# A change to a kernel

A Trainium2 kernel in Tile for eight cores. Each change is traced through the code before it is run; then its result is given, and at the end why.

## The inputs

From the reference program:

~~~python
D_MODEL = 1024
BATCH = 1
SEQ = 512
DEPTH = 2
CTX_LEN = 256
GRID_W = 64
HEAD_DIM = 64
D_MIX = D_MODEL
NA_HEADS = D_MIX // (4 * HEAD_DIM)
NA_WIDTH = NA_HEADS * HEAD_DIM
CONV_CH = D_MIX // 4
WA_HEADS = D_MIX // (2 * HEAD_DIM)
WA_KV_HEADS = WA_HEADS // 4
WA_QW = WA_HEADS * HEAD_DIM
WA_KVW = WA_KV_HEADS * HEAD_DIM
NA_WIN_ROWS = 8
NA_WIN_COLS = 16
CONV_WIDTH = 3
WA_WINDOW = 128
WA_BLOCK = 128
FFN_DIM = 4 * D_MODEL
ROPE_BASE = 10000.0
EPS = 1e-6
NEG_INF = -1e30
IN_SPLITS = (NA_WIDTH, NA_WIDTH, NA_WIDTH, CONV_CH, CONV_CH, CONV_CH, WA_QW, WA_KVW, WA_KVW)
IN_OFF = tuple(int(v) for v in np.cumsum((0,) + IN_SPLITS))
IN_WIDTH = IN_OFF[-1]
kernel_name = "hymba_natten_shortconv_swa_prefix_dit"
_drawn_inputs = setup_float32
def setup_float32(seed: int = 0) -> dict:
    key = jax.random.key(0)
    ks = jax.random.split(key, 21)
    f32 = jnp.float32
    def nrm(k, shape, s):
        return jax.random.normal(k, shape, f32) * s
    return {
        "x": nrm(ks[0], (BATCH, SEQ, D_MODEL), 1.0),
        "c": nrm(ks[1], (BATCH, D_MODEL), 1.0),
        "ctx": nrm(ks[2], (BATCH, CTX_LEN, D_MODEL), 1.0),
        "c_ctx": nrm(ks[3], (D_MODEL,), 1.0),
        "w_mod": nrm(ks[4], (DEPTH, D_MODEL, 6 * D_MODEL), 0.5 * D_MODEL ** -0.5),
        "b_mod": nrm(ks[5], (DEPTH, 6 * D_MODEL), 0.02),
        "g_norm1": 1.0 + nrm(ks[6], (DEPTH, D_MODEL), 0.02),
        "g_norm2": 1.0 + nrm(ks[7], (DEPTH, D_MODEL), 0.02),
        "w_in": nrm(ks[8], (DEPTH, D_MODEL, IN_WIDTH), D_MODEL ** -0.5),
        "na_q_gain": 1.0 + nrm(ks[9], (DEPTH, HEAD_DIM), 0.02),
        "na_k_gain": 1.0 + nrm(ks[10], (DEPTH, HEAD_DIM), 0.02),
        "na_rpb": nrm(ks[11], (DEPTH, NA_HEADS, 2 * NA_WIN_ROWS - 1, 2 * NA_WIN_COLS - 1), 0.1),
        "conv_w": nrm(ks[12], (DEPTH, CONV_WIDTH, CONV_CH), CONV_WIDTH ** -0.5),
        "conv_bias": nrm(ks[13], (DEPTH, CONV_CH), 0.02),
        "wa_q_gain": 1.0 + nrm(ks[14], (DEPTH, HEAD_DIM), 0.02),
        "wa_k_gain": 1.0 + nrm(ks[15], (DEPTH, HEAD_DIM), 0.02),
        "wa_sink": nrm(ks[16], (DEPTH, WA_HEADS), 0.5),
        "g_out": 1.0 + nrm(ks[17], (DEPTH, D_MIX), 0.02),
        "w_o": nrm(ks[18], (DEPTH, D_MIX, D_MODEL), D_MIX ** -0.5),
        "w_fc1": nrm(ks[19], (DEPTH, D_MODEL, FFN_DIM), D_MODEL ** -0.5),
        "w_fc2": nrm(ks[20], (DEPTH, FFN_DIM, D_MODEL), FFN_DIM ** -0.5),
    }
def setup_float32(seed=0):
    import zlib
    import numpy as np
    out = dict(_drawn_inputs(seed))
    spreads = {}
    factors = {'g_norm1': 6.416,
     'g_norm2': 4.627,
     'na_q_gain': 8.0,
     'na_k_gain': 8.0,
     'na_rpb': 8.0,
     'conv_bias': 64.0,
     'wa_q_gain': 8.0,
     'wa_k_gain': 8.0,
     'wa_sink': 8.0,
     'g_out': 6.621}
    for name, (base, spread) in spreads.items():
        noise = np.random.default_rng([zlib.crc32(name.encode()), seed]).standard_normal(out[name].shape)
        drawn = base * np.exp(spread * noise) if base else spread * noise
        out[name] = __import__('jax').numpy.asarray(drawn.astype(out[name].dtype))
    for name, factor in factors.items():
        out[name] = (out[name] * factor).astype(out[name].dtype)
    return out
def setup_inputs():
    return {k: jnp.asarray(v).astype(jnp.bfloat16) for k, v in setup_float32(0).items()}
~~~

## The kernel

This version passes the check below. Parts that the changes do not touch are left out, as marked.

~~~python
import numpy as np
import ml_dtypes
import concourse.bass as bass
from concourse import mybir
A = mybir.AluOpType
AF = mybir.ActivationFunctionType
BF = mybir.dt.bfloat16
F32 = mybir.dt.float32
HF = mybir.dt.float16
FR = mybir.dt.float32r
ALL = ("core_a", "core_b", "hbm")
J4 = ("core_a", "core_b")
GROUPS = [list(range(8))]
EPS = 1e-6
NEG = -1e30
T0 = 32
def input_shard_spec():
    return {
        "x": (None, None, ALL),
        "ctx": (None, None, ALL),
        "c": (None, ALL),
        "c_ctx": (ALL,),
# ... lines 23 to 33 left out
def _tables():
# ... lines 35 to 46 left out
    sq = np.zeros((128, 3, 128), np.float32)
# ... lines 48 to 81 left out
    return rope, sq, wm, nm, eh, sel, ind
def run(g):
    for _ in g:
        pass
def chain(*gs):
    for g in gs:
        yield from g
def pipe(gs):
    live = []
    gs = list(gs)
    while gs or live:
        if gs:
            live.insert(0, gs.pop(0))
        for g in list(live):
            try:
                next(g)
            except StopIteration:
                live.remove(g)
        yield
def wait(n):
    for _ in range(n):
        yield
def turns(*gs):
    for g in gs:
        next(g, None)
        yield
class Steps:
    def __init__(self, g):
        self.g = g
    def __iter__(self):
        return self
    def __next__(self):
        return next(self.g)
def weave(main, fill, every, drain=True):
    n = 0
    for _ in main:
        n += 1
        if n % every == 0:
            next(fill, None)
        yield
    if drain:
        yield from fill
def kernel(tc, ins, outs):
    nc = tc.nc
    out = outs[0]
    rope_np, sq_np, wm_np, nm_np, eh_np, sel_np, ind_np = _tables()
    bf = lambda a: np.ascontiguousarray(a).astype(ml_dtypes.bfloat16)
    hf = lambda a: np.ascontiguousarray(a).astype(np.float16)
    cn = np.zeros((128, 584), np.uint16)
    cn[:, 0:384] = hf(sq_np.reshape(128, 384)).view(np.uint16)
# ... lines 132 to 148 left out
    with ExitStack() as es:
        W = es.enter_context(tc.sbuf_pool(name="weights", bufs=1))
        C = es.enter_context(tc.sbuf_pool(name="consts", bufs=1))
        K = es.enter_context(tc.sbuf_pool(name="keep", bufs=1))
        T = es.enter_context(tc.sbuf_pool(name="tmp", bufs=2))
        PS = es.enter_context(tc.psum_pool(name="ps", bufs=1))
        def b1(name="b1"):
            return PS.tile([128, 512], F32, name=name, tag="b1", bufs=4)
        def b2(name="b2"):
            return PS.tile([128, 1024], F32, name=name, tag="b2", bufs=2)
        def warm(n):
            d = b1("warm")
            for _ in range(n):
                nc.tensor.matmul(d[:], lhsT=identb, rhs=cs[:, 0:512], start=True, stop=True)
        ET = mybir.EngineType
        es.enter_context(tc.manual_schedule(engines={ET.PE, ET.SP, ET.Pool, ET.DVE, ET.Activation}))
        dma = nc.sync.dma_start
        cs = C.tile([128, 584], BF, name="cs")
        xin = T.tile([128, 6, 128], BF, name="xin", tag="P", bufs=3)
        v1 = C.tile([16, 128], BF, name="v1")
        v2 = C.tile([20, 128], BF, name="v2")
        nc.gpsimd.memset(v2[:], 0.0)
        adma = nc.scalar.dma_start
        dma(out=xin[:, 2:6], in_=ins["x"][0].rearrange("(t p) c -> p t c", p=128))
# ... lines 173 to 175 left out
        rpb_in = C.tile([22, 31], BF, name="rpb_in")
# ... lines 177 to 179 left out
        v0 = C.tile([2, 128], BF, name="v0")
# ... lines 181 to 186 left out
        wmod = [W.tile([128, 6, 8, 128], BF, name="wmod", tag="wmod") for l in range(2)]
        def load_mod(l, m0, m1):
            dma(out=wmod[l][:, m0:m1].rearrange("p m r c -> p (m r c)"), in_=ins["w_mod"][l][:, 1024 * m0:1024 * m1])
        def fence(ap):
            scr = T.tile([1, 4], ap.dtype, name="scr", tag="scr" + str(ap.dtype), bufs=4)
            dma(out=scr[0:1, 0:1], in_=ap)
        load_mod(0, 0, 2)
        pid_g = nc.gpsimd.partition_id()
        gdma = nc.gpsimd.dma_start
        gdma(out=v1[0:12], in_=ins["b_mod"].rearrange("l (m c) -> (l m) c", m=6)[:, bass.ds(pid_g * 128, 128)])
        gdma(out=v1[12:14], in_=ins["g_norm1"][:, :])
        gdma(out=v1[14:16], in_=ins["g_norm2"][:, :])
        win = [W.tile([128, 8, 10, 64], BF, name=f"win{l}") for l in range(2)]
        wo = [W.tile([128, 4, 2, 128], BF, name=f"wo{l}") for l in range(2)]
        w1 = [W.tile([128, 8, 512], BF, name=f"w1{l}") for l in range(2)]
        w2 = [W.tile([128, 4, 1024], BF, name=f"w2{l}") for l in range(2)]
        def load_win(l, part):
            src = ins["w_in"][l].rearrange("(k p) c -> p k c", p=128)
            na = lambda b, dst: dma(out=win[l][:, :, dst], in_=src[:, :, bass.ds(j_s * 64 + 256 * b, 64)])
            if part == 0:
                dma(out=win[l][:, :, 0], in_=src[:, :, bass.ds(g_s * 64 + 2048, 64)])
                na(1, 1)
                dma(out=win[l][:, :, 4:6].rearrange("p k a c -> p k (a c)"), in_=src[:, :, bass.ds(j_s * 128 + 1536, 128)])
            else:
                na(4, 6)
                na(0, 7)
                na(5, 8)
                na(3, 9)
                na(2, 2)
                dma(out=win[l][:, :, 3], in_=src[:, :, bass.ds(g_s * 64 + 2176, 64)])
        def load_wo(l):
            s = ins["w_o"][l]
            dma(out=wo[l][:, :, 0], in_=s[512:1024].rearrange("(j p) c -> p j c", p=128))
            dma(out=wo[l][64:128, :, 1], in_=s[0:256].rearrange("(j p) c -> p j c", p=64))
            dma(out=wo[l][0:64, :, 1], in_=s[256:512].rearrange("(j p) c -> p j c", p=64))
        def load_ffn(l):
            dma(out=w1[l][:], in_=ins["w_fc1"][l].rearrange("(k p) c -> p k c", p=128))
            dma(out=w2[l][:], in_=ins["w_fc2"][l].rearrange("(k p) c -> p k c", p=128))
        gdma(out=v2[4:6, 0:64], in_=ins["wa_q_gain"][:, :])
        gdma(out=v2[4:6, 64:128], in_=ins["wa_q_gain"][:, :])
        gdma(out=v2[6:8, 64:128], in_=ins["na_k_gain"][:, :])
        gdma(out=v2[6:8, 0:64], in_=ins["wa_k_gain"][:, :])
        gdma(out=v2[8:10, 64:128], in_=ins["na_q_gain"][:, :])
        dma(out=v2[10:16, 0:64], in_=ins["conv_w"].rearrange("l t c -> (l t) c"))
        dma(out=v2[16:18, 0:64], in_=ins["conv_bias"][:, :])
        dma(out=v2[0:2], in_=ins["g_out"][:, bass.ds(j_s * 128 + 512, 128)])
        dma(out=v2[18:20, 0:64], in_=ins["g_out"][:, bass.ds(j_s * 128 + 576, 64)])
        dma(out=v2[2:4, 64:128], in_=ins["g_out"][:, bass.ds(j_s * 64, 64)])
        dma(out=v2[2:4, 0:64], in_=ins["g_out"][:, bass.ds(j_s * 64 + 256, 64)])
        rk = C.tile([128, 2, 512], HF, name="rk")
        rq = C.tile([128, 2, 256], HF, name="rq")
        wm = C.tile([128, 2, 640], BF, name="wm")
        sink_b = C.tile([128, 4], BF, name="sink_b")
        sel_f = T.tile([24, 4, 128], F32, name="sel_f", tag="ms", bufs=2)
        ident, rot, hmean = sqc[:, 0, :], sqc[:, 1, :], sqc[:, 2, :]
        identb = C.tile([128, 128], BF, name="identb")
        nc.vector.tensor_copy(identb[:], ident)
        identb = identb[:]
        offs = C.tile([128, 2], F32, name="offs")
        nc.vector.tensor_copy(offs[:], cs[:, 582:584])
        hmean = C.tile([128, 128], BF, name="hmeanb")
        nc.vector.tensor_copy(hmean[:], sqc[:, 2, :])
        eps_t = C.tile([128, 1], F32, name="eps_t")
        nc.vector.memset(eps_t[:], EPS)
        eps2_t = C.tile([128, 1], F32, name="eps2_t")
        nc.vector.memset(eps2_t[:], EPS * EPS)
        o8e = C.tile([8, 128], FR, name="o8e")
        nc.vector.memset(o8e[:].bitcast(F32), EPS / 1024)
        o8 = C.tile([8, 128], FR, name="o8")
        nc.vector.memset(o8[:].bitcast(F32), 1.0 / 1024)
        ones = C.tile([128, 1], BF, name="ones")
        nc.vector.memset(ones[:], 1.0)
        xT = [K.tile([128, 256], F32, name=f"xT{c}") for c in range(3)]
        for c in range(3):
            pt = PS.tile([128, 512], F32, name="b1", tag="b1", bufs=4)
            ptb = pt[:].bitcast(BF)
            for t in range(2):
                nc.tensor.transpose(ptb[:, t * 128:(t + 1) * 128], xin[:, 2 * c + t], identb)
            nc.vector.tensor_copy(xT[c][:], ptb[:, 0:256])
        pw0 = b1("warm")
        nc.tensor.matmul(pw0[:, 0:2], lhsT=identb, rhs=cs[:, bass.ds(t128, 2)], start=True, stop=True)
        nc.tensor.matmul(pw0[:, 2:4], lhsT=identb, rhs=cs[:, bass.ds(t256, 2)], start=True, stop=True)
        hc = [K.tile([128, 8, 320], HF, name="hc")] * 2
        hx = [K.tile([128, 8, 576], HF, name="hx")] * 2
        ox = [K.tile([128, 8, 512], BF, name="ox")] * 2
        h2b = [K.tile([128, 8, 256], BF, name=f"h2_{c}") for c in range(3)]
        yab = [K.tile([128, 8, 256], BF, name=f"ya_{c}") for c in range(3)]
        oc = yab[0]
        sgh = K.tile([8, 768], FR, name="sgh")
        sgzb = [sgh[:, 256 * c:256 * c + 256] for c in range(3)]
        sgox = K.tile([24, 256], FR, name="sgox")
        sgoc = sgox[:, 0:128]
        mgb = {n: K.tile([128, 8, 2 * n], F32, name=f"mg{n}") for n in (2, 4, 6)}
        s2gb = [K.tile([128, 8, 4], HF, name=f"s2g{l}") for l in range(2)]
# ... lines 281 to 283 left out
        def gather(dst, src, pattern):
            recv = next(sems)
            kw = {"rearrange": pattern} if "S" in pattern.split("->")[0] else {"repeat": pattern}
            inc = cc.remote_dma_broadcast_einops(dst, src, remote_sem=recv, **kw)
            cc.wait_inc(recv, inc, acquire=[dst])
        def square(c):
            sq = T.tile([128, 256], BF, name="sq", tag="sq")
            nc.scalar.activation(sq[:], xT[c][:], AF.Square)
            return sq
        def sums(sq, st):
            ps = b1()
            nc.tensor.matmul(ps[0:1, 0:256], lhsT=ones[:], rhs=sq[:], start=True, stop=True)
            nc.vector.tensor_copy(st, ps[0:1, 0:256])
        def send_stats(chunks, sg):
            n = len(chunks)
            st = T.tile([1, 256], FR, name="st") if n == 1 else T.tile([1, 768], FR, name="st3", tag="ms", bufs=2)
            for i, c in enumerate(chunks):
                sums(square(c), st[:, i * 256:(i + 1) * 256])
            gather(sg, st[:, 0:256 * n], "R p f -> S (R p) f")
            return sg
        def log_ms(sg, i):
            ps = b1()
            nc.tensor.matmul(ps[:, 0:256], lhsT=o8[:], rhs=sg[:, i * 256:(i + 1) * 256], start=True, stop=True)
            r = T.tile([128, 256], F32, name="ln_x", tag="rs_h", bufs=3)
            nc.scalar.activation(r[:], ps[:, 0:256], AF.Ln, bias=eps_t[:])
            return r
        def stats_rs(sg, n):
            res = []
            for i in range(n):
                r = log_ms(sg, i)
                rs = T.tile([128, 256], F32, name="rs_x", tag="rs_h", bufs=3)
                nc.scalar.activation(rs[:], r[:], AF.Exp, scale=-0.5)
                res.append(rs)
            return res
        pv = b1()
        pvb = pv[:].bitcast(BF)
        nc.tensor.transpose(pvb[:, 0:2], v0[:], identb[0:2, 0:2])
        cT = C.tile([128, 2], F32, name="cT")
        nc.vector.tensor_copy(cT[:], pvb[:, 0:2])
        cm = C.tile([128, 2], F32, name="cm")
# ... lines 324 to 327 left out
        silu = C.tile([128, 2], HF, name="silu")
# ... lines 329 to 332 left out
        vT1 = C.tile([128, 16], F32, name="vT1")
        nc.vector.tensor_copy(vT1[:], pvb[:, 0:16])
        mod = [C.tile([128, 6, 2], F32, name=f"mod{l}") for l in range(2)]
        amp = [C.tile([128, 2, 2], F32, name=f"amp{l}") for l in range(2)]
        def modulate(l, lo, hi):
            n = hi - lo
            ps = b1()
            for r in range(8):
                for m in range(n):
                    o = 2 * (r * n + m)
                    nc.tensor.matmul(ps[:, o:o + 2], lhsT=wmod[l][:, lo + m, r], rhs=silu[:], start=True, stop=True)
            yield
            mp = T.tile([128, 8, 12], F32, name="mp", bufs=1)
            nc.vector.tensor_copy(mp[:, :, 0:2 * n], ps[:, 0:16 * n].rearrange("p (r f) -> p r f", r=8))
            mg = mgb[n]
            gather(mg[:], mp[:, :, 0:2 * n], "R p S f -> S p R f")
            yield
            sm = T.tile([128, 6, 2], F32, name="msum")
            nc.vector.tensor_reduce(sm[:, 0:n].rearrange("p m c -> p (m c)"), mg[:].rearrange("p r f -> p f r"), axis=mybir.AxisListType.X, op=A.add)
            nc.vector.tensor_tensor(mod[l][:, lo:hi], sm[:, 0:n], vT1[:, 6 * l + lo:6 * l + hi].unsqueeze(2).to_broadcast([128, n, 2]), A.add)
            for i in range(2):
                if lo <= 3 * i + 1 < hi:
                    nc.vector.tensor_scalar(amp[l][:, i], mod[l][:, 3 * i + 1], 1.0, vT1[:, 12 + 2 * i + l:13 + 2 * i + l], A.add, A.mult)
            if hi == 6:
                s2 = T.tile([128, 2, 2], HF, name="s2")
                nc.vector.tensor_copy(s2[:, 0], mod[l][:, 3])
                nc.vector.tensor_copy(s2[:, 1], mod[l][:, 0])
                gather(s2gb[l][:], s2[:].rearrange("p a b -> p (a b)"), "R p f -> S p R f")
            yield
        def cond(c):
            return 1 if c == 0 else 0
        def make_h(l, c, rs):
            t = T.tile([128, 256], F32, name="hpre", tag="rt1")
            k = cond(c)
            nc.vector.scalar_tensor_tensor(t[:], xT[c][:], amp[l][:, 0, k:k + 1], rs[:], A.mult, A.mult)
            h = T.tile([128, 256], HF, name="hown", bufs=3)
            nc.vector.tensor_scalar(h[:], t[:], mod[l][:, 0, k:k + 1], None, A.add)
            return h
        sg0 = send_stats([1, 2, 0], sgh[:])
        m0 = modulate(0, 0, 2)
        next(m0)
        next(m0)
        nbias = C.tile([128, 2, 2, 768], BF, name="nbias")
        prp = b1()
        prpb = prp[:].bitcast(BF)
        nc.tensor.transpose(prpb[0:31, 0:22], rpb_in[:], identb[0:22, 0:22])
        rpbT = C.tile([128, 22], BF, name="rpbT")
        nc.vector.memset(rpbT[:], 0.0)
        nc.vector.tensor_copy(rpbT[0:31], prpb[0:31, 0:22])
        tz = T.tile([128, 2, 12, 64], BF, name="tz", tag="ms", bufs=2)
        tzp = [b2("tz"), b2("tz")]
        def tz_mm(g):
            ps = tzp[g // 2][:, 512 * (g % 2):512 * (g % 2) + 352]
            nc.tensor.matmul(ps, lhsT=identb, rhs=nm[:, 16 * g:16 * g + 16].unsqueeze(2).to_broadcast([128, 16, 22]), start=True, stop=False)
            for kk in range(16):
                kc = 16 * g + kk
                for a in range(2):
                    nc.tensor.matmul(ps[64 * a:64 * a + 64, kk * 22:kk * 22 + 22], lhsT=eh[:, 63 - kc:127 - kc], rhs=rpbT[:], start=False, stop=(kk == 15))
        def tz_add(g):
            ps = tzp[g // 2][:, 512 * (g % 2):512 * (g % 2) + 352]
            for a in range(2):
                h_ = slice(64 * a, 64 * a + 64)
                dst, src = tz[h_, :, a:a + 11, 16 * g:16 * g + 16], ps[h_, :].rearrange("p (k l s) -> p l s k", k=16, l=2)
                if g != 2:
                    nc.scalar.copy(dst, src)
                else:
                    nc.vector.tensor_copy(dst, src)
        tz_mm(0)
        rs0 = stats_rs(sg0, 3)
        pv2 = b1()
        pv2b = pv2[:].bitcast(BF)
        nc.tensor.transpose(pv2b[:, 0:20], v2[:], identb[0:20, 0:20])
        tz_mm(1)
        tz_mm(2)
        warm(5)
        run(m0)
        run(m0)
        fence(sg0[0:1, 0:1].bitcast(F32))
        load_win(0, 0)
        for l in range(1):
            nc.gpsimd.memset(hc[l][:, :, T0 - 1:T0], 0.0)
            nc.gpsimd.memset(hc[l][:, :, T0 + 256:T0 + 257], 0.0)
            nc.gpsimd.memset(hx[l][:, :, T0 - 1:T0], 0.0)
            nc.gpsimd.memset(hx[l][:, :, T0 + 512:T0 + 513], 0.0)
        def send_h1(l, c, rs):
            h = make_h(l, c, rs)
            dst = hc[l][:, :, T0:T0 + 256] if c == 0 else hx[l][:, :, T0 + 256 * (c - 1):T0 + 256 * c]
            gather(dst, h[:], "R p f -> S p R f")
        for i, c in enumerate((1, 2, 0)):
            send_h1(0, c, rs0[i])
        fence(hx[0][0:1, 0, T0:T0 + 1])
        dma(out=rk[:], in_=rope_d[0].rearrange("a p t -> p a t"))
        load_win(0, 1)
        dma(out=rq[:], in_=rope_d[1].rearrange("a p t -> p a t")[:, :, bass.ds(p_s * 256, 256)])
        dma(out=wm[:], in_=wm_d[bass.ds(p_s, 1)].rearrange("o q i k -> (o q) i k"))
        dma(out=sink_b[:], in_=ins["wa_sink"].rearrange("l h -> (l h)").partition_broadcast(128))
        fence(hc[0][0:1, 0, T0:T0 + 1])
        dma(out=sel_f[:], in_=sel_d[:, :, :, :].rearrange("r a g c -> r (a g) c"))
        load_mod(0, 2, 6)
        load_wo(0)
        load_ffn(0)
        vT2 = C.tile([128, 20], F32, name="vT2")
        nc.vector.tensor_copy(vT2[:], pv2b[:, 0:20])
        nc.vector.tensor_scalar(vT2[:, 4:6], vT2[:, 4:6], -0.125, None, A.mult)
        nc.vector.tensor_scalar(vT2[:, 8:10], vT2[:, 8:10], -0.125, None, A.mult)
        for g in range(3):
            tz_add(g)
        def bias_table():
            tz_mm(3)
            tz_add(3)
            for l in range(2):
                for i in range(2):
                    nc.gpsimd.memset(nbias[:, l, i, 0:256], 0.0)
                    nc.gpsimd.tensor_copy(nbias[:, l, i, 256:768], tz[:, l, 3 - 2 * i:11 - 2 * i, :].rearrange("p s k -> p (s k)"))
        kTc = [K.tile([128, 256], HF, name="kTc")] * 2
        kTx = [K.tile([128, 512], HF, name="kTx")] * 2
        vc = [K.tile([128, 2, 128], HF, name="vc")] * 2
        vx = [K.tile([128, 4, 128], HF, name="vx")] * 2
        def blk(l, k, t):
            return win[l][:, k, 2 * t:2 * t + 2].rearrange("p a c -> p (a c)")
        def proj(l, t, rhs_of, n, tile=b1):
            ps = tile()
            for k in range(8):
                nc.tensor.matmul(ps[:, 0:n], lhsT=blk(l, k, t), rhs=rhs_of(k), start=(k == 0), stop=(k == 7))
            return ps
        def head_sq(ps, n, p0=0):
            sq = T.tile([128, 256], BF, name="sqh")
            nc.scalar.activation(sq[p0:128, 0:n], ps[p0:128, 0:n], AF.Square)
            return sq
        def head_norm(sq, n, p0=0):
            rows = slice(p0, 128)
            pm = b1()
            nc.tensor.matmul(pm[rows, 0:n], lhsT=hmean[rows, p0:128], rhs=sq[rows, 0:n], start=True, stop=True)
            r = T.tile([128, 256], F32, name="rs_h", tag="rs_h", bufs=3)
            nc.scalar.activation(r[rows, 0:n], pm[rows, 0:n], AF.Ln, bias=eps_t[rows])
            nc.scalar.activation(r[rows, 0:n], r[rows, 0:n], AF.Exp, scale=-0.5)
            return r
        def scaled(dst, ps, gain, r, n, p0=0):
            nc.vector.scalar_tensor_tensor(dst, ps[p0:128, 0:n], gain, r[p0:128, 0:n], A.mult, A.mult)
        def rope(qn, tab, dsts):
            pr = b1()
            nc.tensor.matmul(pr[:, 0:256], lhsT=rot, rhs=qn[:], start=True, stop=True)
            t1 = T.tile([128, 256], F32, name="rt1", tag="rt1")
            nc.vector.tensor_tensor(t1[:], qn[:], tab[:, 0], A.mult)
            t2 = T.tile([128, 256], F32, name="rt2", bufs=1)
            nc.vector.tensor_tensor(t2[:], pr[:, 0:256], tab[:, 1], A.mult)
            for dst, p0, pn in dsts:
                nc.vector.tensor_tensor(dst, t1[p0:p0 + pn], t2[p0:p0 + pn], A.add)
        def kgen(l, c):
            h, base = (hc[l], T0) if c == 0 else (hx[l], T0 + 256 * (c - 1))
            ps = proj(l, 0, lambda k: h[:, k, base:base + 256], 256, b2 if c == 2 else b1)
            sq = head_sq(ps, 256)
            yield
            r = head_norm(sq, 256)
            gain = vT2[:, 6 + l:7 + l]
            if c == 0:
                scaled(kTc[l][:], ps, gain, r, 256)
            else:
                qn = T.tile([128, 256], HF, name="qn")
                scaled(qn[:], ps, gain, r, 256)
                yield
                rope(qn, rk[:, :, 256 * (c - 1):256 * c], [(kTx[l][:, 256 * (c - 1):256 * c], 0, 128)])
        def vgen(l, c):
            h, base = (hc[l], T0) if c == 0 else (hx[l], T0 + 256 * (c - 1))
            pv_ = b1()
            for t in range(2):
                for k in range(8):
                    nc.tensor.matmul(pv_[:, 128 * t:128 * t + 128], lhsT=h[:, k, base + 128 * t:base + 128 * t + 128], rhs=blk(l, k, 1), start=(k == 0), stop=(k == 7))
            dst = vc[l][:, 0:2] if c == 0 else vx[l][:, 2 * (c - 1):2 * c]
            yield
            nc.scalar.copy(dst, pv_[:, 0:256].rearrange("p (t c) -> p t c", t=2))
            yield
        def mixbufs():
            return {"op": T.tile([128, 512], BF, name="op"), "sq": T.tile([128, 256], BF, name="sqo", bufs=1), "sqw": T.tile([64, 2, 256], BF, name="sqw", bufs=1)}
        def qargs(l, is_x):
            return (256, hx[l], t256) if is_x else (128, hc[l], t128)
        def qwgen(l, is_x, res):
            n, h, off = qargs(l, is_x)
            qw = T.tile([64, 2, 256], HF, name="qw")
            res["qw"] = qw
            ps = proj(l, 2, lambda k: h[:, k, bass.ds(off + T0, n)], n, b2)
            sq = head_sq(ps, n)
            yield
            r = head_norm(sq, n)
            gain = vT2[:, 4 + l:5 + l]
            if is_x:
                qn = T.tile([128, 256], HF, name="qn")
                scaled(qn[:], ps, gain, r, 256)
                yield
                rope(qn, rq, [(qw[:, 0, :], 0, 64), (qw[:, 1, :], 64, 64)])
            else:
                for hh in range(2):
                    s = slice(64 * hh, 64 * hh + 64)
                    nc.vector.scalar_tensor_tensor(qw[:, hh, 0:n], ps[s, 0:n], gain[s], r[s, 0:n], A.mult, A.mult)
        def qngen(l, is_x, res):
            n, h, off = qargs(l, is_x)
            ps4 = proj(l, 3, lambda k: h[:, k, bass.ds(off + T0, n)], n, b2)
            sq = head_sq(ps4, n, 64)
            cb = T.tile([64, 256], HF, name="cb", bufs=2)
            nc.scalar.copy(cb[:, 0:n], ps4[0:64, 0:n])
            res["cb"] = cb
            yield
            r4 = head_norm(sq, n, 64)
            qn = T.tile([128, 256], HF, name="qna")
            res["qn"] = qn
            scaled(qn[64:128, 0:n], ps4, vT2[64:128, 8 + l:9 + l], r4, n, 64)
        def convgen(l, is_x, res):
            n, h, off = qargs(l, is_x)
            ps5 = proj(l, 4, lambda k: h[:, k, bass.ds(off + (T0 - 1), n + 2)], n + 2)
            cx = T.tile([128, 258], F32, name="cx", tag="cx", bufs=1)
            hi = slice(0, 64)
            op, sqo = res["op"], res["sq"]
            yield
            nc.scalar.copy(cx[hi, 0:n + 2], ps5[64:128, 0:n + 2])
            yield
            u = T.tile([128, 258], F32, name="cu", bufs=1)
            nc.vector.tensor_tensor(u[hi, 0:n + 2], ps5[hi, 0:n + 2], cx[hi, 0:n + 2], A.mult)
            yield
            y = T.tile([128, 256], F32, name="cy", bufs=1)
            yt = T.tile([128, 258], F32, name="cyt", tag="cx", bufs=1)
            cw = lambda t: vT2[hi, 10 + 3 * l + t:11 + 3 * l + t]
            nc.gpsimd.tensor_scalar(y[hi, 0:n], u[hi, 0:n], cw(0), vT2[hi, 16 + l:17 + l], A.mult, A.add)
            for t in (1, 2):
                nc.gpsimd.tensor_scalar(yt[hi, 0:n], u[hi, t:t + n], cw(t), None, A.mult)
                nc.gpsimd.tensor_tensor(y[hi, 0:n], y[hi, 0:n], yt[hi, 0:n], A.add)
            nc.gpsimd.tensor_tensor(y[hi, 0:n], res["cb"][:, 0:n], y[hi, 0:n], A.mult)
            yield
            nc.gpsimd.tensor_tensor(sqo[hi, 0:n], y[hi, 0:n], y[hi, 0:n], A.mult)
            nc.gpsimd.tensor_scalar(op[hi, n:2 * n], y[hi, 0:n], vT2[hi, 2 + l:3 + l], None, A.mult)
            yield
        def attention(l, is_x, res):
            ni = 2 if is_x else 1
            nq = 128 * ni
            kW = 5 if is_x else 2
            kN = 6 if is_x else 2
            qw, qn, op, sqo = res["qw"], res["qn"], res["op"], res["sq"]
            ptw = T.tile([128, 5, 2, 256], HF, name="ptw", tag="ptw", bufs=1)
            ptn = T.tile([128, 6, 256], HF, name="ptn", bufs=1)
            wr, nr = slice(0, 64), slice(64, 128)
            blocks = [("n", 0, i) for i in range(ni)] + [("w", h, i) for i in range(ni) for h in range(2)]
            nb = len(blocks)
            Ss, Ms, Ps, Rs = {}, {}, {}, {}
            def scores(b):
                kind, h, i = blocks[b]
                S = b2() if is_x else b1("S")
                qs = slice(128 * i, 128 * i + 128)
                if kind == "n":
                    lq = qn[nr, qs]
                    nc.tensor.matmul(S[:, 0:256], lhsT=lq, rhs=kTc[l][nr, :], start=True, stop=True)
                    if is_x:
                        nc.tensor.matmul(S[:, 256:512], lhsT=lq, rhs=kTx[l][nr, 0:256], start=True, stop=True)
                        nc.tensor.matmul(S[:, 512:768], lhsT=lq, rhs=kTx[l][nr, 256:512], start=True, stop=True)
                else:
                    lq = qw[:, h, qs]
                    nc.tensor.matmul(S[:, 0:256], lhsT=lq, rhs=kTc[l][wr, :], start=True, stop=True)
                    if is_x:
                        nc.tensor.matmul(S[:, 256:512], lhsT=lq, rhs=kTx[l][wr, bass.ds(t128, 256)], start=True, stop=True)
                        nc.tensor.matmul(S[:, 512:640], lhsT=lq, rhs=kTx[l][wr, bass.ds(t128 + 256, 128)], start=True, stop=True)
                Ss[b] = S
            def nkeys(b):
                return 128 * (kN if blocks[b][0] == "n" else kW)
            def exps(b):
                kind, h, i = blocks[b]
                nk = nkeys(b)
                mask = nbias[:, l, i, 0:nk] if kind == "n" else wm[:, i, 0:nk]
                sink_ap = sink[:, 2 * l + h:2 * l + h + 1] if kind == "w" else None
                ms = T.tile([128, 776], F32, name="ms", tag="ms", bufs=2)
                m = T.tile([128, 1], F32, name="m", bufs=4)
                if kind == "w":
                    nc.vector.tensor_copy(ms[:, nk:nk + 1], sink_ap)
                nc.vector.tensor_tensor_reduce(out=ms[:, 0:nk], in0=Ss[b][:, 0:nk], in1=mask, scale=1.0,
                                               scalar=sink_ap if kind == "w" else 3.0e38, op0=A.add, op1=A.min, accum_out=m[:])
                n = nk + 1 if kind == "w" else nk
                P = T.tile([128, 776], HF, name="P", tag="P", bufs=3)
                s = T.tile([128, 1], F32, name="ssum", bufs=4)
                nc.scalar.activation(P[:, 0:n], ms[:, 0:n], AF.Exp, bias=m[:], scale=-1.0, accum_out=s[:])
                Ps[b], Rs[b] = P, s
            def norms(b):
                nk = nkeys(b)
                rc = T.tile([128, 1], F32, name="rcp", bufs=4)
                nc.vector.reciprocal(rc[:], Rs[b][:])
                nc.vector.tensor_scalar(Ps[b][:, 0:nk], Ps[b][:, 0:nk], rc[:], None, A.mult)
            def transposes(b):
                pt = b1("pt")
                ptb = pt[:].bitcast(HF)
                for kt in range(nkeys(b) // 128):
                    nc.tensor.transpose(ptb[:, 128 * kt:128 * kt + 128], Ps[b][:, 128 * kt:128 * kt + 128], ident)
                return ptb[:, 0:nkeys(b)].rearrange("p (k q) -> p k q", q=128)
            def evac(b, pt):
                kind, h, i = blocks[b]
                qs = slice(128 * i, 128 * i + 128)
                if kind == "n":
                    nc.scalar.copy(ptn[:, 0:kN, qs], pt)
                elif b >= nb - 2:
                    nc.vector.tensor_copy(ptw[:, 0:kW, h, qs], pt)
                else:
                    nc.scalar.copy(ptw[:, 0:kW, h, qs], pt)
            def pvna():
                po = b1("po")
                for kt in range(kN):
                    lv = vc[l][:, kt, 0:64] if kt < 2 else vx[l][:, kt - 2, 0:64]
                    nc.tensor.matmul(po[64:128, 0:nq], lhsT=lv, rhs=ptn[:, kt, 0:nq], start=(kt == 0), stop=(kt == kN - 1))
                return po
            def pvna_out(po):
                nc.vector.tensor_scalar(op[64:128, nq:2 * nq], po[64:128, 0:nq], vT2[64:128, 2 + l:3 + l], None, A.mult)
                nc.scalar.activation(sqo[64:128, 0:nq], po[64:128, 0:nq], AF.Square)
            def pvwa(i):
                pw = b1("pw")
                pwv = pw[0:64, 0:256].rearrange("p (h q) -> p h q", h=2)
                qs = slice(128 * i, 128 * i + 128)
                for kt in range(kW):
                    if kt < 2:
                        lv = vc[l][:, kt, 64:128]
                    else:
                        lv = vx[l][:, bass.ds(p_t + (kt - 2), 1), 64:128].rearrange("p o c -> p (o c)")
                    nc.tensor.matmul(pwv, lhsT=lv, rhs=ptw[:, kt, :, qs], start=(kt == 0), stop=(kt == kW - 1))
                return pwv, qs
            def pvwa_out(pwv, qs):
                nc.scalar.activation(res["sqw"][:, :, qs], pwv, AF.Square)
                for h in range(2):
                    g_ = vT2[0:64, l:l + 1] if h == 0 else vT2[0:64, 18 + l:19 + l]
                    if h == 0 or qs.stop < nq:
                        nc.vector.tensor_scalar(op[64 * h:64 * h + 64, qs], pwv[:, h], g_, None, A.mult)
                    else:
                        nc.scalar.activation(op[64 * h:64 * h + 64, qs], pwv[:, h], AF.Copy, scale=g_)
            lag = 3 if is_x else 4
            pv = {ni + lag: (pvna, pvna_out, ())}
            for i in range(ni):
                pv[nb + lag - ni + 1 + i] = (pvwa, pvwa_out, (i,))
            pend = None
            for k in range(nb + lag + 1):
                pt = transposes(k - lag) if 0 <= k - lag < nb else None
                if k == 0:
                    scores(0)
                if 0 <= k - 1 < nb:
                    exps(k - 1)
                if k + 1 < nb:
                    scores(k + 1)
                now = None
                if k in pv:
                    now = pv[k][1], pv[k][0](*pv[k][2])
                if 0 <= k - 2 < nb:
                    norms(k - 2)
                if pt is not None:
                    evac(k - lag, pt)
                if pend:
                    pend[0](*(pend[1] if isinstance(pend[1], tuple) else (pend[1],)))
                if k == nb + lag - 1:
                    send_nc(l, is_x, res)
                pend = now
                yield
            if pend:
                pend[0](*(pend[1] if isinstance(pend[1], tuple) else (pend[1],)))
        def send_nc(l, is_x, res):
            n = 256 if is_x else 128
            dst = ox[l] if is_x else oc
            gather(dst[:, :, n:2 * n], res["op"][:, n:2 * n], "R p f -> S p R f")
        def mixgen(l, is_x, res):
            n = 256 if is_x else 128
            dst = ox[l] if is_x else oc
            ps = b1()
            nc.tensor.matmul(ps[0:3, 0:n], lhsT=ind[:, 1], rhs=res["sq"][:, 0:n], start=True, stop=False)
            for h in range(2):
                nc.tensor.matmul(ps[0:3, 0:n], lhsT=ind[0:64, 0], rhs=res["sqw"][:, h, 0:n], start=False, stop=(h == 1))
            gather(dst[:, :, 0:n], res["op"][:, 0:n], "R p f -> S p R f")
            st = T.tile([3, 256], FR, name="sto", tag="sto", bufs=1)
            nc.vector.tensor_copy(st[:, 0:n], ps[0:3, 0:n])
            sg = sgox if is_x else sgoc
            gather(sg[:], st[:, 0:n], "R p f -> S (R p) f")
            yield
        def wogen(l, c):
# ... lines 704 to 711 left out
            lr = T.tile([128, 512], F32, name="lnr", tag="ms", bufs=2)
            rt = T.tile([128, 2, 256], HF, name="rso", tag="rso", bufs=2)
# ... lines 714 to 717 left out
            on = [T.tile([128, 4, 256], HF, name="on", bufs=2) for _ in range(2)]
            yield
            def scale(t):
                if c:
                    src = ox[l][:].rearrange("p (j h) f -> p j h f", h=2)[:, :, c - 1, t * n:t * n + n]
                    nc.vector.tensor_tensor(on[t][:], src, rt[:, t].unsqueeze(1).to_broadcast([128, 4, 256]), A.mult)
                else:
                    src = oc[:].rearrange("p (j h) f -> p j h f", h=2)
                    for hf in range(2):
                        o = 128 * hf
                        nc.vector.tensor_tensor(on[t][:, :, o:o + n], src[:, :, hf, t * n:t * n + n], rt[:, t, o:o + n].unsqueeze(1).to_broadcast([128, 4, n]), A.mult)
# ... lines 729 to 738 left out
            z = T.tile([128, 256], BF, name="z", tag="z")
# ... lines 740 to 744 left out
            st = T.tile([1, 256], FR, name="st")
# ... lines 746 to 750 left out
        def late(l, c):
            k = cond(c)
            r = log_ms(sgz[c], 0)
            inv[l, c] = T.tile([128, 256], BF, name="inv")
            nc.scalar.activation(inv[l, c][:], r[:], AF.Exp, scale=0.5, bias=offs[:, k:k + 1])
            rs2[l, c] = T.tile([128, 256], F32, name="rs2", bufs=3)
            nc.scalar.activation(rs2[l, c][:], r[:], AF.Exp, scale=-1.0)
        b1r = [C.tile([128, 512], HF, name=f"b1r{l}") for l in range(2)]
        for l in range(2):
            nc.gpsimd.memset(b1r[l][:], 0.0)
        def ffn_bias(l):
            s2g = s2gb[l]
# ... lines 763 to 766 left out
            bs = T.tile([128, 8], HF, name="bs", bufs=1)
# ... lines 768 to 776 left out
        def ffn(l, c):
            hh = h2[l, c]
            hm = T.tile([128, 4, 256], BF, name="hm", bufs=1)
            def fc1(ps, m, bias):
                up = ps[:, 256 * (m % 2):256 * (m % 2) + 256] if m < 2 else ps[:, 0:256]
                col = slice(128 * m, 128 * m + 128)
                if not bias:
                    for k in range(8):
                        nc.tensor.matmul(up, lhsT=w1[l][:, k, col], rhs=hh[:, k], start=(k == 0), stop=False)
                else:
                    nc.tensor.matmul(up, lhsT=b1r[l][:, col], rhs=inv[l, c][:], start=False, stop=True)
            def act(ps, m0, m1):
                n = 256 * (m1 - m0)
                rl = T.tile([128, 512], BF, name="rl", bufs=1)
                nc.scalar.activation(rl[:, 0:n], ps[:, 0:n], AF.Relu)
                nc.vector.scalar_tensor_tensor(hm[:, m0:m1].rearrange("p a b -> p (a b)"), ps[:, 0:n], 0.0, rl[:, 0:n], A.max, A.mult)
            ua, ub = b2("up"), b2("up")
            fc1(ua, 0, False)
# ... lines 795 to 811 left out
            y = T.tile([128, 8, 256], BF, name="ypart", bufs=1)
            if (l, c) == (1, 2):
                ya[l, c] = yab[c]
                for th in range(2):
                    ts = slice(128 * th, 128 * th + 128)
                    dn = [b1("dn"), b1("dn")]
                    def fc2h(m, ks):
                        for k in ks:
                            nc.tensor.matmul(dn[m // 4][:, 128 * (m % 4):128 * (m % 4) + 128], lhsT=w2[l][:, k, 128 * m:128 * m + 128], rhs=hm[:, k, ts], start=(k == 2), stop=(k == 3))
                    if th == 0:
                        fc2h(0, (2, 0, 1))
# ... lines 823 to 838 left out
            def fc2(m, ks):
                if m // 2 not in tiles:
                    tiles[m // 2] = b1("dn")
                d = tiles[m // 2][:, 256 * (m % 2):256 * (m % 2) + 256]
                for k in ks:
                    nc.tensor.matmul(d, lhsT=w2[l][:, k, 128 * m:128 * m + 128], rhs=hm[:, k], start=(k == 2), stop=(k == 3))
            fc2(0, (2, 0, 1))
            fc2(2, (2, 0, 1))
# ... lines 847 to 862 left out
        def ffn_out(l, c):
            if l == 1:
                fin = hx[0][:].rearrange("p a b -> p (a b)")[:, 2048 * (c - 1):2048 * c].bitcast(BF).rearrange("p (t r c) -> p t r c", t=2, r=8)
                for t in range(2):
                    xt = T.tile([128, 128], BF, name="xt", tag="sq")
# ... lines 868 to 880 left out
            t = T.tile([128, 256], F32, name="hpre", tag="rt1")
# ... lines 882 to 886 left out
            st = T.tile([1, 256], FR, name="st")
# ... lines 888 to 893 left out
        cg = C.tile([128, 1], F32, name="cg")
        cxa = []
        def ctx_pre():
            nc.vector.tensor_tensor(cg[:], mod[0][:, 5, 1:2], amp[1][:, 0, 1:2], A.mult)
            cxa.append(T.tile([128, 256], F32, name="rt2", bufs=1))
            nc.gpsimd.tensor_scalar(cxa[0][:], xT[0][:], amp[1][:, 0, 1:2], None, A.mult)
        def ctx_send():
            ps = b1()
            for r in range(8):
                nc.tensor.matmul(ps[:, 0:256], lhsT=identb, rhs=ya[0, 0][:, r], start=(r == 0), stop=(r == 7))
            t = T.tile([128, 256], F32, name="hpre", tag="rt1")
            nc.vector.tensor_tensor(t[:], ps[:, 0:256], rs2[0, 0][:], A.mult)
            z = T.tile([128, 256], HF, name="hown", bufs=3)
# ... lines 907 to 912 left out
            st = T.tile([1, 256], FR, name="st")
# ... lines 914 to 917 left out
        def kv_bias():
            ps = b1()
            for k in range(8):
                nc.tensor.matmul(ps[0:2, 0:256], lhsT=s2gb[1][:, k, 2:4], rhs=win[1][:, k, 0:4].rearrange("p a c -> p (a c)"), start=(k == 0), stop=(k == 7))
            nc.vector.tensor_copy(kvr[0:2, 0:256], ps[0:2, 0:256])
        civ = []
        def ctx_k():
# ... lines 925 to 929 left out
            iv = T.tile([128, 256], HF, name="hown", bufs=3)
# ... lines 931 to 939 left out
            rk_ = T.tile([128, 256], F32, name="rs_h", tag="rs_h", bufs=3)
# ... lines 941 to 944 left out
        def ctx_v():
# ... lines 946 to 949 left out
            rc = T.tile([128, 2], F32, name="rcol")
            nc.scalar.activation(rc[:], pc[:, 0:4].rearrange("p (t o) -> p t o", o=2)[:, :, 0], AF.Ln, bias=eps_t[:])
            nc.scalar.activation(rc[:], rc[:], AF.Exp, scale=-0.5)
            pv_ = b1()
            for t in range(2):
                for k in range(8):
                    nc.tensor.matmul(pv_[:, 128 * t:128 * t + 128], lhsT=h[:, k, T0 + 128 * t:T0 + 128 * t + 128], rhs=blk(1, k, 1), start=(k == 0), stop=False)
                nc.tensor.matmul(pv_[:, 128 * t:128 * t + 128], lhsT=iv[:, 128 * t:128 * t + 128], rhs=kvr[:, 128:256], start=False, stop=True)
            yield
            for t in range(2):
                nc.scalar.activation(vc[1][:, t], pv_[:, 128 * t:128 * t + 128], AF.Copy, scale=rc[:, t:t + 1])
            yield
        dgt = C.tile([128, 128], HF, name="dgt")
        identf = C.tile([128, 128], F32, name="identf")
        nc.gpsimd.tensor_copy(identf[:], sqc[:, 0, :])
        rcol, xtok, sgz = {}, {}, {}
        def finprep(c):
            xtok[c] = T.tile([128, 2, 128], F32, name="xtok", tag="rt1")
            pt = b1("pt")
            for t in range(2):
                nc.tensor.transpose(pt[:, 128 * t:128 * t + 128], xT[c][:, 128 * t:128 * t + 128], identf[:])
            nc.vector.tensor_copy(xtok[c][:].rearrange("p t c -> p (t c)"), pt[:, 0:256])
            pc = b1("pc")
            for t in range(2):
                nc.tensor.matmul(pc[:, 2 * t:2 * t + 2], lhsT=sgz[c][:, 128 * t:128 * t + 128], rhs=o8[:, 0:2], start=True, stop=True)
            rcol[c] = T.tile([128, 2], F32, name="rcol")
            nc.scalar.activation(rcol[c][:], pc[:, 0:4].rearrange("p (t o) -> p t o", o=2)[:, :, 0], AF.Ln, bias=eps_t[:])
            nc.scalar.activation(rcol[c][:], rcol[c][:], AF.Exp, scale=-1.0)
            yield
        def once(f, *a):
            f(*a)
            yield
        sel = C.tile([24, 4, 128], FR, name="sel")
        sink = C.tile([128, 4], F32, name="sink")
        nc.gpsimd.tensor_scalar(sink[:], sink_b[:], -1.0, None, A.mult)
        xq, cq = mixbufs(), {}
        def seq(*items):
            for gs in items:
                for g in gs:
                    step(g)
                yield
        def step(g, n=1):
            for _ in range(n):
                next(g, None)
        k1, k2, k0, v1_, v2_, v0_ = kgen(0, 1), kgen(0, 2), kgen(0, 0), vgen(0, 1), vgen(0, 2), vgen(0, 0)
        qw, qn, cv = qwgen(0, True, xq), qngen(0, True, xq), convgen(0, True, xq)
        run(turns(k1, k2, k1, once(bias_table), k0, k2, k1, qw, k0, k2, qw, qn, qw, qn, cv))
        mg0 = modulate(0, 2, 6)
        run(weave(attention(0, True, xq), seq((v1_, cv), (v0_, v1_, cv), (v2_, v0_, cv), (v2_, cv), (), (), (mg0,), (mg0,)), 1))
        nc.vector.tensor_copy(sel[:], sel_f[:])
        def mixer(l, between):
            mix = mixgen(l, True, xq)
            next(mix)
            between()
            if l:
                warm(9)
            a, b, fb = wogen(l, 1), wogen(l, 2), ffn_bias(l)
            step(a)
            step(b)
            warm(4)
            step(a, 2)
            step(b)
            step(a)
            step(fb)
            step(a)
            step(b)
            step(fb)
            step(b)
            return b
        cpj = Steps(pipe([qwgen(0, False, cq), qngen(0, False, cq), convgen(0, False, cq)]))
        def between0():
            step(mg0)
            cq.update(mixbufs())
            step(cpj, 4)
        wb = mixer(0, between0)
        catt = Steps(attention(0, False, cq))
        l02, l12 = once(late, 0, 2), once(late, 1, 2)
        run(weave(ffn(0, 1), seq((wb, catt), (catt,), (catt, cpj), (catt, cpj), (catt, cpj), (catt, cpj), (catt,), (catt, l02)), 1))
        run(chain(catt, cpj))
        fence(inv[0, 1][0:1, 0:1])
        load_mod(1, 0, 3)
# ... lines 1031 to 1036 left out
        m1 = modulate(1, 0, 6)
        run(weave(ffn(0, 2), seq((cmix, m1), (m1,), (), (cwo, cwo), (f1, cwo, f1, cwo), (cwo,), (f1,), (m1,)), 1))
        ctx_pre()
        run(weave(ffn(0, 0), seq((f1,), (f2, f2), (f2,), (), (), (f2,)), 1))
        xq = mixbufs()
        nc.vector.tensor_scalar(dgt[:], identf[:], mod[1][:, 5, 0:1], None, A.mult)
        k1, k2, v1_, v2_ = kgen(1, 1), kgen(1, 2), vgen(1, 1), vgen(1, 2)
        qw, qn, ck, cv = qwgen(1, True, xq), qngen(1, True, xq), ctx_k(), convgen(1, True, xq)
        step(k1)
        kv_bias()
        run(turns(k2, k1, f0, k2, qw, f0, v1_, f0, k1, qw, qn, v1_, k2, qw, qn, v2_, ck, v2_, cv, ck, ck))
        fence(kTc[1][0:1, 0:1])
        load_wo(1)
        load_ffn(1)
        pv = ctx_v()
        run(weave(attention(1, True, xq), seq((cv, pv), (cv, pv), (cv,), (cv,)), 1))
        wb = mixer(1, lambda: None)
        run(weave(ffn(1, 1), chain(once(step, wb), wait(1), finprep(1), finprep(2), wait(1), l12), 1))
        o1, o2 = ffn_out(1, 1), ffn_out(1, 2)
        run(weave(ffn(1, 2), seq((), (), (), (o1,), (o1,), (), ()), 1))
        run(o1)
        warm(2)
        step(o2)
        warm(2)
        step(o2)
~~~

## The check

Each version is built for the chip and then run in the instruction-level simulator with its race detector on. The run must end, and the outputs must be finite and agree with the reference within bounds. A version can fail by a data race, a semaphore race, a deadlock, NaN or inf, wrong values, a read of memory that it has not written, or a refusal by the build. The simulator fills memory that was never written with NaN and refuses most reads of bytes that still belong to an earlier tile. Tile gives a tile its slot at its first write; tiles of one tag take their slots in the order in which the code first writes them, while other ready work may be reordered; a deadlock over slots is found when the kernel is built.

## Change 1, to the kernel above

~~~diff
--- before.py
+++ after.py
@@ -237,7 +237,7 @@
         rq = C.tile([128, 2, 256], HF, name="rq")
         wm = C.tile([128, 2, 640], BF, name="wm")
         sink_b = C.tile([128, 4], BF, name="sink_b")
-        sel_f = T.tile([24, 4, 128], F32, name="sel_f", tag="ms", bufs=2)
+        sel_f = T.tile([24, 4, 128], F32, name="sel_f", tag="hm", bufs=1)
         ident, rot, hmean = sqc[:, 0, :], sqc[:, 1, :], sqc[:, 2, :]
         identb = C.tile([128, 128], BF, name="identb")
         nc.vector.tensor_copy(identb[:], ident)
@@ -379,7 +379,7 @@
         rpbT = C.tile([128, 22], BF, name="rpbT")
         nc.vector.memset(rpbT[:], 0.0)
         nc.vector.tensor_copy(rpbT[0:31], prpb[0:31, 0:22])
-        tz = T.tile([128, 2, 12, 64], BF, name="tz", tag="ms", bufs=2)
+        tz = T.tile([128, 2, 12, 64], BF, name="tz", tag="ypart", bufs=1)
         tzp = [b2("tz"), b2("tz")]
         def tz_mm(g):
             ps = tzp[g // 2][:, 512 * (g % 2):512 * (g % 2) + 352]
@@ -440,10 +440,11 @@
         def bias_table():
             tz_mm(3)
             tz_add(3)
-            for l in range(2):
-                for i in range(2):
-                    nc.gpsimd.memset(nbias[:, l, i, 0:256], 0.0)
-                    nc.gpsimd.tensor_copy(nbias[:, l, i, 256:768], tz[:, l, 3 - 2 * i:11 - 2 * i, :].rearrange("p s k -> p (s k)"))
+            layer_table(0)
+        def layer_table(l):
+            for i in range(2):
+                nc.gpsimd.memset(nbias[:, l, i, 0:256], 0.0)
+                nc.gpsimd.tensor_copy(nbias[:, l, i, 256:768], tz[:, l, 3 - 2 * i:11 - 2 * i, :].rearrange("p s k -> p (s k)"))
         kTc = [K.tile([128, 256], HF, name="kTc")] * 2
         kTx = [K.tile([128, 512], HF, name="kTx")] * 2
         vc = [K.tile([128, 2, 128], HF, name="vc")] * 2
@@ -528,11 +529,11 @@
             n, h, off = qargs(l, is_x)
             ps4 = proj(l, 3, lambda k: h[:, k, bass.ds(off + T0, n)], n, b2)
             sq = head_sq(ps4, n, 64)
+            yield
+            r4 = head_norm(sq, n, 64)
             cb = T.tile([64, 256], HF, name="cb", bufs=2)
             nc.scalar.copy(cb[:, 0:n], ps4[0:64, 0:n])
             res["cb"] = cb
-            yield
-            r4 = head_norm(sq, n, 64)
             qn = T.tile([128, 256], HF, name="qna")
             res["qn"] = qn
             scaled(qn[64:128, 0:n], ps4, vT2[64:128, 8 + l:9 + l], r4, n, 64)
@@ -560,7 +561,7 @@
             nc.gpsimd.tensor_tensor(sqo[hi, 0:n], y[hi, 0:n], y[hi, 0:n], A.mult)
             nc.gpsimd.tensor_scalar(op[hi, n:2 * n], y[hi, 0:n], vT2[hi, 2 + l:3 + l], None, A.mult)
             yield
-        def attention(l, is_x, res):
+        def attention(l, is_x, res, mid=None):
             ni = 2 if is_x else 1
             nq = 128 * ni
             kW = 5 if is_x else 2
@@ -666,6 +667,8 @@
                     scores(0)
                 if 0 <= k - 1 < nb:
                     exps(k - 1)
+                if k == 1 and mid:
+                    mid()
                 if k + 1 < nb:
                     scores(k + 1)
                 now = None
@@ -980,8 +983,6 @@
             f(*a)
             yield
         sel = C.tile([24, 4, 128], FR, name="sel")
-        sink = C.tile([128, 4], F32, name="sink")
-        nc.gpsimd.tensor_scalar(sink[:], sink_b[:], -1.0, None, A.mult)
         xq, cq = mixbufs(), {}
         def seq(*items):
             for gs in items:
@@ -993,9 +994,12 @@
                 next(g, None)
         k1, k2, k0, v1_, v2_, v0_ = kgen(0, 1), kgen(0, 2), kgen(0, 0), vgen(0, 1), vgen(0, 2), vgen(0, 0)
         qw, qn, cv = qwgen(0, True, xq), qngen(0, True, xq), convgen(0, True, xq)
-        run(turns(k1, k2, k1, once(bias_table), k0, k2, k1, qw, k0, k2, qw, qn, qw, qn, cv))
+        run(turns(k1, k2, k1, once(bias_table), k0, k2, k1, qw, k0, k2, qw, qn, qn, cv))
+        sink = C.tile([128, 4], F32, name="sink")
+        nc.gpsimd.tensor_scalar(sink[:], sink_b[:], -1.0, None, A.mult)
         mg0 = modulate(0, 2, 6)
-        run(weave(attention(0, True, xq), seq((v1_, cv), (v0_, v1_, cv), (v2_, v0_, cv), (v2_, cv), (), (), (mg0,), (mg0,)), 1))
+        run(weave(attention(0, True, xq, lambda: step(qw)), seq((v1_, cv), (v0_, v1_, cv), (v2_, v0_, cv), (v2_, cv), (), (), (mg0,), (mg0,)), 1))
+        layer_table(1)
         nc.vector.tensor_copy(sel[:], sel_f[:])
         def mixer(l, between):
             mix = mixgen(l, True, xq)
~~~

### Trace

1. Hunks in diff order.
 - `sel_f` ([24,4,128] F32) moves from tag "ms" (bufs 2) to tag "hm" (bufs 1).
 - `tz` ([128,2,12,64] BF) moves from "ms" to "ypart" (bufs 1).
 - `bias_table` fills only layer 0 of `nbias`; the new `layer_table(l)` holds the loop body.
 - `qngen`: allocation and ACT copy of `cb` move behind the yield and `head_norm`.
 - `attention` gains `mid`, called at k == 1 between `exps(0)` and `scores(2)`.
 - `sink` and its Pool negation move behind the projection `turns`.
 - The layer-0 `turns` loses the third `qw`; `step(qw)` becomes `mid`.
 - `layer_table(1)` is called after attention(0).

2. Tag "hm". The other user is `hm = T.tile([128, 4, 256], BF, name="hm", bufs=1)`: 4·256·2 = 2048 bytes per partition. `sel_f` needs 4·128·4 = 2048. The size does not grow and the buffer counts agree. With one slot, does `hm` collide with `sel_f`? `sel_f` is first written by the DMA from `sel_d`, and last read by `nc.vector.tensor_copy(sel[:], sel_f[:])`, which stands before `mixer` and before `ffn(0, 1)`. `hm` therefore waits for an earlier DVE instruction that needs only the DMA, so the slot is handed on without a cycle.

3. Tag "ypart". `y` is 8·256·2 = 4096 bytes, `tz` 2·12·64·2 = 3072, so it fits. `tz` is written by `tz_add(0..2)`, then `tz_add(3)` in `bias_table`, and last read in `layer_table(1)`. `y` is created only in `ffn`, first run after the layer-0 `mixer`. Could the Pool copies in turn wait for something after `y`? They need only `tz`, and each precedes the ffn code in program order. The release comes in time. Tag "ms" loses two tenants; `st3`, attention's `ms` and `lr` remain, with more room than before.

4. Contents of `nbias`. For l=0, i=0 the slice of `tz` is 3:11, for i=1 it is 1:9. `tz_add` writes 0:11 on the lower 64 partitions (a=0) and 1:12 on the upper ones (a=1), for k in 0:64 over g=0..3. Every byte read is written. `nbias[:, 1]` is first read in attention(1), `mask = nbias[:, l, i, 0:nk]`, long after `layer_table(1)`. Columns 0:256 come from the memset and 256:768 from 8·64 = 512 elements. Layer 0 is filled in `once(bias_table)`, ahead of attention(0). Pool touches SBUF only, as the hardware demands.

5. Step count of `qw`. The is_x generator has two yields: trip one projects and squares, trip two does `head_norm` and `scaled`, trip three does `rope`. The new `turns` lists `qw` twice, so exactly `rope` remains. Does attention read the tile too early? It binds `res["qw"]` (set in trip one) at its start, which only holds a handle. With ni = 2 the blocks are n0, n1, then four "w". k=0 issues `scores(0)` and `scores(1)`, both "n", reading `qn`. At k=1: `exps(0)`, `mid()`, `scores(2)`. The first read `lq = qw[:, h, qs]` is in `scores(2)`, after both `rope` writes. The lambda looks up the kernel's `qw`, rebound only for layer 1, so it steps the right generator. The other attention calls leave `mid` as None.

6. Buffers over the deferred `rope`. The "qn" tag has the pool's 2 slots: k1, k2, then qw. k1's `rope` is at place 7 of `turns`, ahead of qw's second trip, so qw gets that slot; nobody else allocates "qn" until layer 1. `rt1` and the one-buffer `rt2` have no user woven between k=0 and k=1. `rq` was loaded by DMA earlier.

7. PSUM "b1", four slots. After k=0 the fill opens v1_'s `pv_`; `ps5` of cv is already live. At k=1 `pr` is the third. The k=1 fill steps v0_ (fourth), then v1_'s copy and cv's multiply, which frees `ps5`. The k=2 fill opens v2_, by which time `pr`, `ps5` and v1_'s tile have their last reads issued. No fifth live tile is required.

8. PSUM "b2", two slots. Order: k2, qw's `ps`, `ps4`, S0, S1, S2. S0 follows the release of qw's `ps` by `scaled` in trip two; S1 that of `ps4` by `cb` and `scaled`, both in qn's second trip before attention. S2 needs `exps(0)` to finish with S0.

9. Cross-engine cycle? On DVE `exps(0)` precedes the `rope` ops; on PE the `pr` matmul precedes `scores(2)`. `pr` needs `qn`, written earlier on DVE; t2 needs `pr`; `scores(2)` needs `qw`. `exps(0)` waits on `scores(0)`, issued before all of this. Every arrow points backwards in program order, so the chain is acyclic. The Trainium skill warns that same-engine read-after-write needs a semaphore; the DVE t1/t2/add chain gets its waits from Tile's tracking, since these are ordinary tiles.

10. Moved `cb`. Its only reader is convgen's fourth trip, `res["cb"][:, 0:n]`. Layer 0: qn twice, then cv once in `turns`; the fourth cv trip is in the attention weave. Context `pipe`: qn's second trip is tick 3, cv's fourth is tick 6. Layer 1: qn's second trip precedes cv's first. The handle and bytes exist. `scaled` already held `ps4` to that trip, so PSUM lifetime hardly changes.

11. Moved `sink`. It is written on Pool after the layer-0 table and before attention's first use at `exps(2)`. `attention` is called only after the name is bound. `sink_b` is loaded earlier by DMA.

12. Gathers: none is added, removed or reordered, so `next(sems)` hands out the same sequence. Moved reads touch local tiles, not broadcast destinations.

13. Left-out lines of wogen, ffn, ffn_out and ctx_* could hold further tenants of tags; nothing printed suggests one for "hm" or "ypart" before the mixer. The riskiest access is `scores(2)` reading `qw`, closed by `mid()` standing before `scores(k + 1)` at k = 1. The forecast is a pass.

Verdict before the run: it passes the check (chance of passing: 90 in 100).

### Result

The version passed the check.

## Why change 1 passed

A near version deadlocked:

~~~text
concourse.bass_interp.DeadlockException: Deadlock detected!
Tile ms_672 (needed by I-674, InstCustomDveAnt from kernel.py::604) is waiting for a slot of tag 'ms' (without tag= or offset=, a tile's tag is its name) of pool 'tmp' (bufs=2); all of that tag's slots are held by sel_f_163, tz_281.
If the tiles on a line above must be live at the same time, raise bufs= for their tag or give some of them another tag.
Core 0, ins I-677, InstActivation from kernel.py::609 deadlocked waiting for instruction I-674, InstCustomDveAnt from kernel.py::604 to complete in instruction I-677
[cut]
~~~

From that version to this one:

~~~diff
--- before.py
+++ after.py
@@ -238,5 +238,5 @@
         wm = C.tile([128, 2, 640], BF, name="wm")
         sink_b = C.tile([128, 4], BF, name="sink_b")
-        sel_f = T.tile([24, 4, 128], F32, name="sel_f", tag="ms", bufs=2)
+        sel_f = T.tile([24, 4, 128], F32, name="sel_f", tag="hm", bufs=1)
         ident, rot, hmean = sqc[:, 0, :], sqc[:, 1, :], sqc[:, 2, :]
         identb = C.tile([128, 128], BF, name="identb")
@@ -380,5 +380,5 @@
         nc.vector.memset(rpbT[:], 0.0)
         nc.vector.tensor_copy(rpbT[0:31], prpb[0:31, 0:22])
-        tz = T.tile([128, 2, 12, 64], BF, name="tz", tag="ms", bufs=2)
+        tz = T.tile([128, 2, 12, 64], BF, name="tz", tag="ypart", bufs=1)
         tzp = [b2("tz"), b2("tz")]
         def tz_mm(g):
~~~

The riskiest point is the slots of tag "ms" during layer-0 attention. The change moves the last read of `tz` into `layer_table(1)`, issued after that attention; `sel_f` is likewise read only afterwards, by `nc.vector.tensor_copy(sel[:], sel_f[:])`. Each block of `exps` takes an "ms" tile.

The near version kept both tiles in "ms" with bufs=2. Its message says `ms_672`, needed by I-674, waits while `sel_f_163` and `tz_281` hold all slots. Both releases stand behind the attention that needs the slot, so nothing can move. I-674 is likely the `tensor_tensor_reduce` of `exps(0)`, and I-677 the Exp activation after it.

Here `tag="hm", bufs=1` and `tag="ypart", bufs=1` take both tiles out of "ms". The printed next tenants, `hm` and `y`, are first written in `ffn`, after both last reads, and are no smaller: 2048 against 2048 bytes and 4096 against 3072.

In the original kernel `tz` and `sel_f` also shared "ms", but `bias_table` filled both layers before attention, which freed the `tz` slot and left one for `ms`. The rule, a slot is reused only after its tile's last access, comes from Tile's slot behaviour and the message.

On a chip. No chip run of this version is shown, and a pass in the simulator leaves that open.

The trace in hindsight. Steps 2 and 3 decided it: both last reads precede the first `ffn`, and "ms" is left to `st3`, attention's `ms` and `lr`. Step 3 passed over that tag in one line and did not say that late reads of `tz` and `sel_f` would have blocked `exps`; step 9's cycle check left tile slots out. The recounts hold: `qw` has three trips, `cb` is read in convgen's fourth, and four "b1" tiles suffice through k=2. Step 13 rested on left-out lines for other tenants of "hm" and "ypart"; the pass shows that none blocks the build or the simulated run.

To carry over. When a tile's last read moves behind a phase, list every tile that still holds a slot of its tag and check that a slot is left for what that phase itself allocates under the tag. If the tile changes to a tag with one slot, check that its last read comes before the new tag's next first write.
